# A change to a kernel

A Trainium2 kernel in Tile. Each change is traced through the code before it is run; then its result is given, and at the end why.

## The inputs

From the reference program:

~~~python
D_MODEL = 1024
BATCH = 1
SEQ = 1024
DEPTH = 1
HEAD_DIM = 64
NA_HEADS = 8
NA_WIDTH = NA_HEADS * HEAD_DIM
NA_KH = 8
NA_KW = 16
GRID_W = 64
SWA_Q_HEADS = 8
SWA_KV_HEADS = 2
SWA_WIDTH = SWA_Q_HEADS * HEAD_DIM
SWA_KV_WIDTH = SWA_KV_HEADS * HEAD_DIM
SWA_WINDOW = 128
SWA_BLOCK = 128
ROPE_THETA = 10000.0
MIX_WIDTH = NA_WIDTH + SWA_WIDTH
LN_EPS = 1e-5
MASK_VALUE = -1e30
SECTION_WIDTHS = (NA_WIDTH, NA_WIDTH, NA_WIDTH, NA_WIDTH, SWA_WIDTH, SWA_KV_WIDTH, SWA_KV_WIDTH, SWA_WIDTH)
IN_WIDTH = sum(SECTION_WIDTHS)
SPLIT_POINTS = tuple(sum(SECTION_WIDTHS[:i + 1]) for i in range(len(SECTION_WIDTHS) - 1))
DEEPNORM_ALPHA = (2.0 * DEPTH) ** 0.25
DEEPNORM_BETA = (8.0 * DEPTH) ** -0.25
kernel_name = "hymba_natten_swa_deepnorm_encoder"
_drawn_inputs = setup_inputs
def setup_inputs(seed: int = 0) -> dict:
    key = jax.random.key(seed)
    k_x, k_in, k_rpb, k_sink, k_out, k_g, k_b = jax.random.split(key, 7)
    x = jax.random.normal(k_x, (BATCH, SEQ, D_MODEL), jnp.float32)
    col_scale = jnp.concatenate([
        jnp.ones((2 * NA_WIDTH,), jnp.float32),
        jnp.full((NA_WIDTH,), DEEPNORM_BETA, jnp.float32),
        jnp.ones((NA_WIDTH + SWA_WIDTH + SWA_KV_WIDTH,), jnp.float32),
        jnp.full((SWA_KV_WIDTH,), DEEPNORM_BETA, jnp.float32),
        jnp.ones((SWA_WIDTH,), jnp.float32),
    ])
    w_in = jax.random.normal(k_in, (DEPTH, D_MODEL, IN_WIDTH), jnp.float32) * (D_MODEL ** -0.5) * col_scale
    rel_pos_bias = 0.02 * jax.random.normal(k_rpb, (DEPTH, NA_HEADS, 2 * NA_KH - 1, 2 * NA_KW - 1), jnp.float32)
    sink_logits = 0.5 * jax.random.normal(k_sink, (DEPTH, SWA_Q_HEADS), jnp.float32)
    w_out = jax.random.normal(k_out, (DEPTH, MIX_WIDTH, D_MODEL), jnp.float32) * (MIX_WIDTH ** -0.5) * DEEPNORM_BETA
    ln_gain = 1.0 + 0.02 * jax.random.normal(k_g, (DEPTH, D_MODEL), jnp.float32)
    ln_bias = 0.02 * jax.random.normal(k_b, (DEPTH, D_MODEL), jnp.float32)
    return {"x": x, "w_in": w_in, "rel_pos_bias": rel_pos_bias, "sink_logits": sink_logits,
            "w_out": w_out, "ln_gain": ln_gain, "ln_bias": ln_bias}
def setup_inputs(seed=0):
    import zlib
    import numpy as np
    out = dict(_drawn_inputs(seed))
    spreads = {}
    factors = {'rel_pos_bias': 64.0, 'sink_logits': 64.0, 'ln_gain': 7.316, 'ln_bias': 7.415}
    for name, (base, spread) in spreads.items():
        noise = np.random.default_rng([zlib.crc32(name.encode()), seed]).standard_normal(out[name].shape)
        drawn = base * np.exp(spread * noise) if base else spread * noise
        out[name] = __import__('jax').numpy.asarray(drawn.astype(out[name].dtype))
    for name, factor in factors.items():
        out[name] = (out[name] * factor).astype(out[name].dtype)
    return out
~~~

## The kernel

This version passes the check below. Parts that the changes do not touch are left out, as marked.

~~~python
from contextlib import ExitStack
import concourse.bass as bass
import concourse.tile as tile
from concourse import mybir
from concourse.masks import make_identity
F32 = mybir.dt.float32
F32R = mybir.dt.float32r
F16 = mybir.dt.float16
I32 = mybir.dt.int32
BF16 = mybir.dt.bfloat16
AF = mybir.ActivationFunctionType
ALU = mybir.AluOpType
S = 1024
D = 1024
HD = 64
GW = 64
ROWS = 16
KT = D // 128
ALPHA = 2.0 ** 0.25
EPS = 1e-5
NEG = -1e30
PSCALE = 2.0 ** 14
QSCALE = 2.0 ** -15
LTT, LPP, BP, BH, BR, ND, NA, NX, F1 = 1, 6, 2, 9, 5, 1, 1, 6, 0.2
NSPLIT, NP = 6, 2
ORDER = ["zb0", "z0", "zb1", "kb", "qb0", "z1", "qb1", "zb2", "qb2", "k0", "qb3", "zb3", "q0", "k1", "q1",
         "k2", "q2", "z2", "k3", "q3", "z3"]
NPRO = 6
NS = 21 - NPRO
ZPRO = (0, 1, 2, 5)
ZSUM = (1, 5, 11, 14)
NR = 8
FILL = ORDER[NPRO:]
FILL_AT = [0, 8, 17, 25, 33, 41, 49, 57, 66, 74, 81, 89, 97, 105, 112, 121, 123.5, 126, 128, 131, 136]
ZTAG = {"z3": "zv", "zb3": "zc", "z2": "zs", "zb1": "zd", "zb2": "ze"}
X1AT = 4
Z3_END = 119
WIN_AT = [186, 202, 218, 234]
VA_AT = [46, 49, 52, 55]
VA_STEP = [(0, 1, 1), (0, 1, 3), (1, 0, 1), (1, 0, 3)]
WO_TAG = ("wor", "wor", "raw", "raw") + ("wr",) * 5 + ("wor", "wor", "raw", "raw", "raw", "wr", "wr")
M_AT = [105, 112, 118, 120]
WO_PRE = (9, 10, 12, 13, 14, 15)
WO_MAX = 56
EO = (4, 5, 6, 7, 0, 1, 2, 3)
WO_AT = [67, 71, 75, 79, 128, 129, 130, 131]
WO_LD = [18, 22, 26, 30, 36, 39, 42, 45, 48, 112, 116, 33, 130, 130]
WIN0 = (0, 8, 24, 40)
WINW = (24, 32, 32, 24)
NROW = (11, 12)
NKEY = tuple(12 * w for w in WINW)
BOFF = (0, 23 * WINW[0], 23 * WINW[0], 23 * (WINW[0] + WINW[1]))
BTOT = 23 * (WINW[0] + WINW[1] + WINW[3])
ROPE_PERM = list(range(0, 16)) + list(range(32, 48)) + list(range(16, 32)) + list(range(48, 64))
SWAP = list(range(16, 32)) + list(range(0, 16))
def hybrid_block(ctx, tc, xT, x, wt, wv, wo, bias, sink, gain, lbias, cos, sin, bmask, out):
    nc = tc.nc
    PS = bass.MemoryType.PSUM
    const = ctx.enter_context(tc.tile_pool(name="const", bufs=1))
    big = ctx.enter_context(tc.tile_pool(name="big", bufs=8))
    wp = ctx.enter_context(tc.tile_pool(name="wp", bufs=3))
    zp = ctx.enter_context(tc.tile_pool(name="zp", bufs=1))
    dram = ctx.enter_context(tc.tile_pool(name="dram", bufs=1, space=bass.MemoryType.DRAM))
    ps2 = ctx.enter_context(tc.tile_pool(name="ps2", bufs=2, space=PS))
    ps1 = ctx.enter_context(tc.tile_pool(name="ps1", bufs=1, space=PS))
    def bank(tag):
        bufs = {"pj": 2, "s": 4, "t": 2}[tag]
        return (ps1 if bufs == 1 else ps2).tile([128, 512], F32, tag=tag, name=f"ps_{tag}", bufs=bufs)
    vd = dram.tile([4, S, 256], F16, name="vd")
    vwin = [dram.tile([4, ROWS, WINW[b] * 256], F16, name=f"vwin{b}") for b in range(4)]
    taken = [0]
    def big_tile(name, shape=(128, 2, 512), dt=F32R):
        n = taken[0]
        taken[0] += 1
        tag = "big" if n < 8 or 16 <= n < 24 or n >= 32 + NS else "big2"
        return big.tile(list(shape), dt, tag=tag, name=name)
    xh, xl, x16h, x16l = {}, {}, {}, {}
    for half in range(2):
# ... lines 79 to 82 left out
    def zslot(name, tag="z"):
        return zp.tile([128, S], F32, tag=tag, name=name, bufs=3 if tag == "z" else 1)
    identf = const.tile([128, 128], F32, name="identf")
    make_identity(nc, identf)
    vb = zp.tile([128, 8, 2, 2, HD], F16, tag="zv", name="vb", bufs=1)
    vsc = const.tile([128, 1], F32, name="vsc")
    vrs = const.tile([128, 1], F32, name="vrs")
    vscb = const.tile([128, 2], F32, name="vscb")
    invt = const.tile([128, 2], F32, name="invt")
    NT = len(ORDER)
    xsc = const.tile([128, 1], F32, name="xsc")
    xrs = const.tile([128, 1], F32, name="xrs")
    NW = NPRO + 1
    wm = const.tile([128, 2 * NPRO + NS], F32, name="wm")
    wg = const.tile([128, NW], F32, name="wg")
    wsc = const.tile([128, NW], F32, name="wsc")
    inv = const.tile([128, NW], F32, name="inv")
    sg = const.tile([128, 3], F32, name="sg")
    cs = const.tile([128, 2, 128], F32, name="cs")
    zc = const.tile([128, 4], F32, name="zc")
    zg = const.tile([128, 1], F32, name="zg")
    msc = const.tile([128, 1], F32, name="msc")
    zcol = const.tile([128, 3], F32, name="zcol")
    wom = const.tile([128, 16], F32, name="wom")
    wog = const.tile([128, 1], F32, name="wog")
    wos = const.tile([128, 1], F32, name="wos")
    oinv = const.tile([128, 1], F32, name="oinv")
    rsg = const.tile([128, 1], F32, name="rsg")
    junk = zp.tile([128, 2048], BF16, tag="ze", name="junk", bufs=1)
    ones = const.tile([128, 128], BF16, name="ones")
    bm = const.tile([128, 384], F32, name="bm")
    sk = const.tile([128, 8], F32, name="sk")
    nsk = const.tile([128, 8], F32, name="nsk")
    raws, parts, tiles = {}, {}, {}
    def stk(kind):
        if kind == "q":
            return tiles["kq"].tile([128, S], F16, tag="qs", name="qs", bufs=4)
        return tiles["kq"].tile([128, S], F16, tag="ks", name="ks", bufs=8)
    ENG = ("act", "dve", "pool", "sp")
    queues = {e: [] for e in ENG}
    clock = {"step": None}
    class Op:
        def __init__(self, eng, fn, deps, prio):
            self.eng, self.fn, self.deps, self.step = eng, fn, [d for d in deps if d is not None], None
            self.prio, self.born, self.lag = prio, clock["step"], 2 if eng == "sp" else 0
        def emit(self):
            self.fn()
            self.step = -1 if clock["step"] is None else clock["step"]
    def enq(eng, fn, *deps, prio=1, after=0):
        op = Op(eng, fn, deps, prio)
        if clock["step"] is not None:
            queues[eng].append(op)
        elif after:
            events.setdefault(ran[0] + after, []).append(op.emit)
        else:
            op.emit()
        return op
    ran, events = [0], {}
    def pop(eng, n, top=1):
        q = queues[eng]
        ready = [op for op in q if op.prio <= top and all(d.step is not None and d.step + d.lag < clock["step"] for d in op.deps)]
        for op in sorted(ready, key=lambda op: op.prio)[:n]:
            q.remove(op)
            op.emit()
    def need(*ops):
        for op in ops:
            if op.step is None:
                need(*op.deps)
                queues[op.eng].remove(op)
                op.emit()
    NH = 2 * len(ORDER)
    NL = NH - 2 * NR
    def w_load(m):
        if m < NL:
            raw = wp.tile([128, 4, 128], F32, tag="wr", name=f"wr{m}", bufs=5)
            nc.sync.dma_start(raw, wt[m // 2, m % 2])
            raws[m] = raw
    def w_split(m):
        if m >= NH:
            return
        def hi():
            h = wp.tile([128, 4, 128], F16, tag="wh", name=f"wh{m}", bufs=4)
            l = wp.tile([128, 4, 128], F16, tag="wl", name=f"wl{m}", bufs=4)
            parts[m] = (h, l)
            nc.scalar.activation(h, raws[m], AF.Copy, scale=scale)
        def lo():
            h, l = parts[m]
            raw = raws.pop(m)
            nc.gpsimd.tensor_scalar(raw, raw, scale, 1.0, op0=ALU.mult, op1=ALU.mult)
            nc.gpsimd.tensor_sub(l, raw, h)
        g = min(m // 2, NPRO)
        scale = wsc[:, g:g + 1]
        o = enq("act", hi, load_ops.get(("w", m)), prio=0.5)
        o = enq("pool", lo, o, prio=0.5)
        w_ops[m] = o
        if m + 5 < NL:
            load_ops["w", m + 5] = enq("sp", lambda: w_load(m + 5), o)
    w_ops, stk_ops, load_ops = {}, {}, {}
    def w_scan(m):
        if m // 2 in ZPRO:
            nc.vector.tensor_reduce(cs[:, m % 2, :], raws[m].rearrange("p k c -> p c k"), axis=mybir.AxisListType.X,
                                    op=ALU.add, apply_absolute_value=True)
            return
        nc.scalar.activation(junk[:, :512], raws[m].rearrange("p k c -> p (k c)"), AF.Abs, accum_out=wm[:, m:m + 1])
    def w_scale(n):
        g, v = wg[:, n:n + 1], inv[:, n:n + 1]
        c, m = (2 * n, 2) if n < NPRO else (2 * NPRO, NS)
        ps = bank("t")
        if n in ZPRO:
            m = 128
            for i in range(2):
                nc.tensor.matmul(ps[:, :m], ones, cs[:, i, :].bitcast(BF16)[:, 1::2], start=(i == 0), stop=(i == 1))
        else:
            nc.tensor.matmul(ps[:, :m], ones, wm.bitcast(BF16)[:, 2 * c + 1:2 * (c + m):2], start=True, stop=True)
        nc.vector.tensor_reduce(g, ps[:, :m], axis=mybir.AxisListType.X, op=ALU.max if n >= NPRO or n in ZPRO else ALU.add)
        nc.vector.tensor_scalar_max(g, g, 2.0 ** -30)
        nc.vector.tensor_scalar(v.bitcast(I32), g.bitcast(I32), 0x7F800000, None, op0=ALU.bitwise_and)
        nc.vector.tensor_scalar(wsc[:, n:n + 1].bitcast(I32), v.bitcast(I32), 0x7F800000, None, op0=ALU.bitwise_xor)
        nc.vector.tensor_scalar(v, v, xrs, 0.5, op0=ALU.mult, op1=ALU.mult)
        nk, nq = ORDER.index("kb"), ORDER.index("qb0")
        if n >= NPRO - 1:
            i = n - NPRO + 1
            nc.vector.tensor_scalar(vscb[:, i:i + 1], v, vsc, 0.5, op0=ALU.mult, op1=ALU.mult)
            nc.vector.tensor_scalar_mul(invt[:, i:i + 1], v, 0.5)
        if n == NPRO:
            for i, (a, b) in enumerate(((nk, nq), (nk, NPRO), (NPRO, NPRO))):
                nc.vector.tensor_scalar(sg[:, i:i + 1], inv[:, a:a + 1], inv[:, b:b + 1], -0.125 / QSCALE ** 2,
                                        op0=ALU.mult, op1=ALU.mult)
            nc.vector.reciprocal(rsg, sg[:, 2:3])
    stks = {}
    def own(kind, p, j):
        if (kind, p, j) not in stks:
            stks[kind, p, j] = stk(kind)
        return stks[kind, p, j]
    def split_hl(h, l, src, scaled, eng):
        def hi():
            if scaled:
                nc.scalar.activation(h(), src, AF.Copy, scale=QSCALE)
            else:
                nc.scalar.copy(h(), src)
        def lo():
            if scaled:
                nc.vector.scalar_tensor_tensor(l(), src, QSCALE, h(), op0=ALU.mult, op1=ALU.subtract)
            else:
                (nc.gpsimd if eng == "pool" else nc.vector).tensor_sub(l(), src, h())
        return hi, lo
    def split_q(p, half, src, dep=None):
        sl = slice(512 * half, 512 * half + 512)
        ops = []
        prio = 0 if dep is None else 1
        eng = "pool" if dep and clock["step"] is not None else "dve"
        for j in range(2):
            a, o = slice(64 * j, 64 * j + 64), slice(64 - 64 * j, 128 - 64 * j)
# ... lines 236 to 238 left out
            ops.append(enq(eng, lo, o1, prio=prio, after=32 if dep else 0))
            stk_ops.setdefault((p, j, half), []).append(ops[-1])
        return ops
    def split_k(p, half, src, dep=None):
        sl = slice(512 * half, 512 * half + 512)
        ops = []
        prio = 0 if dep is None else 1
        eng = "pool" if dep and clock["step"] is not None else "dve"
        for j in range(2):
            a, o = slice(64 * j, 64 * j + 64), slice(64 - 64 * j, 128 - 64 * j)
            hi, lo = split_hl(lambda j=j, a=a: own("kh", p, j)[a, sl], lambda j=j, a=a: own("kl", p, j)[a, sl],
                              src[a], dep is None, eng)
            def dup_(w, j=j, a=a, o=o):
                t = own(w, p, j)
                nc.gpsimd.tensor_copy(t[o, sl], t[a, sl])
# ... lines 254 to 260 left out
    def rope(ps, half):
        live = clock["step"] is not None
        sl = slice(512 * half, 512 * half + 512)
        eng, mul = ("pool", nc.gpsimd) if live else ("dve", nc.vector)
        raw = tiles["ap"].tile([128, 512], F32, tag="va", name="rp_raw", bufs=6)
        sw = tiles["ap"].tile([128, 512], F32, tag="va", name="rp_sw", bufs=6)
        o1 = enq("act", lambda: nc.scalar.activation(raw, ps, AF.Copy, scale=QSCALE), prio=0)
        o2 = enq("dve", lambda: nc.vector.stream_shuffle(sw, raw, SWAP), o1, after=2)
        o3 = enq(eng, lambda: mul.tensor_mul(raw, raw, tiles["cos"][:, sl]), o2, after=3)
        o4 = enq(eng, lambda: mul.tensor_mul(sw, sw, tiles["sin"][:, sl]), o2, after=3)
        o5 = enq(eng, lambda: mul.tensor_add(raw, raw, sw), o3, o4, after=4)
        return raw, o1, o5
    def evac(name, half, ps):
        sl = slice(512 * half, 512 * half + 512)
        kind = name.rstrip("0123")
        p = int(name[-1]) if name[-1].isdigit() else 0
        n = ORDER.index(name)
        if kind in ("kb", "qb"):
            raw, o1, o5 = rope(ps, half)
# ... lines 280 to 289 left out
        if half == 0:
            zt[e] = zslot(f"z{e}", ZTAG.get(name, "z"))
        if name in ORDER[:3]:
            nc.scalar.activation(zt[e][:, sl], ps, AF.Silu, scale=inv[:, n:n + 1])
            return []
        half_inv = invt[:, 0:1] if n < NPRO else invt[:, 1:2]
        o = enq("act", lambda: nc.scalar.activation(zt[e][:, sl], ps, AF.Tanh, scale=half_inv), prio=0)
        o2 = enq("dve", lambda: nc.vector.scalar_tensor_tensor(
            zt[e][:, sl], zt[e][:, sl], 1.0, ps, op0=ALU.add, op1=ALU.mult), o, prio=0)
        stk_ops.setdefault(name, []).append(o2)
        return [o2]
    def z_col(e):
        i = 0 if e in (4, 0, 5) else 1 if e == 1 else 2
        return zcol[:, i:i + 1]
    groups = []
    def new_group():
        if len(groups) >= 2:
            need(*groups[-2])
        return bank("pj")
    def project(name):
        n = ORDER.index(name)
        w_split(2 * n + 2)
        for half in range(2):
            ps = new_group()
            for k in range(KT):
                if k % 4 == 0:
                    need(w_ops[2 * n + k // 4])
                h, l = parts[2 * n + k // 4]
                if n + 2 < NPRO and half == 0 and k == 4:
                    w_scan(2 * n + 4)
                if n + 2 < NPRO and half == 1 and k == 0:
                    w_scan(2 * n + 5)
                if half == 0 and k == 4:
                    w_split(2 * n + 3)
                if n + 2 < NPRO and half == 1 and k == 6:
                    w_scale(n + 2)
                for i, (a, b) in enumerate(((h, x16h), (h, x16l), (l, x16h))):
                    mv = b[half, k]
                    if name[0] == "q" and name[1] != "b":
                        mv = mv.rearrange("p (r b c) -> p b r c", b=4, r=8)
                    nc.tensor.matmul(ps, a[:, k % 4, :], mv,
                                     start=(k == 0 and i == 0), stop=(k == KT - 1 and i == 2))
                    if not (k == KT - 1 and i == 2):
                        yield
            groups.append(evac(name, half, ps))
            yield
    fill = []
    def run_to(c):
        while ran[0] < c:
            pump(1)
            ran[0] += 1
            for fn in events.pop(ran[0], ()):
                fn()
    def pump(n):
        while n > 0 and fill:
            try:
                next(fill[0])
                n -= 1
            except StopIteration:
                fill.pop(0)
    WO_SEQ = [(e, a) for a in range(2) for e in EO[:4]] + [(e, a) for e in EO[4:] for a in range(2)]
    wo_raw = {}
    wo_junk = wp.tile([128, 512], BF16, name="wo_junk", bufs=1)
    def wo_scan(n):
        nc.scalar.activation(wo_junk, wo_raw[n], AF.Abs, accum_out=wom[:, n:n + 1])
    ordered = ExitStack()
    with ExitStack() as vctx:
        vp = vctx.enter_context(tc.tile_pool(name="vp", bufs=2))
        vw = vctx.enter_context(tc.tile_pool(name="vw", bufs=1))
        wvh, wvl = [], []
        warm = vp.tile([128, 128], F16, name="warm", bufs=1)
        nc.vector.memset(warm, 0.0)
        ps = bank("t")
        for _ in range(27):
            nc.tensor.matmul(ps[:, :128], warm, warm, start=True, stop=True)
        nc.vector.memset(ones, 2.0 ** -13)
        def load_x(half, k, cuts=(0, 512)):
            raw = vp.tile([128, 512], F32, tag="xr", name="xraw", bufs=4)
            for q, a, b in zip((nc.scalar, nc.sync) if len(cuts) == 3 else (nc.sync,), cuts, cuts[1:]):
                q.dma_start(raw[:, a:b], xT[half, k, :, a:b])
                yield
            for a, b in zip(cuts, cuts[1:]):
                (nc.scalar.copy if len(cuts) == 2 else nc.vector.tensor_copy)(xh[half, k][:, a:b], raw[:, a:b])
                yield
            for a, b in zip(cuts, cuts[1:]):
                nc.vector.tensor_sub(xl[half, k][:, a:b], raw[:, a:b], xh[half, k][:, a:b].bitcast(F32))
                yield
        def load_wv(k, cuts=(0, 640)):
            raw = vp.tile([128, 640], F32, tag="wvr", name="wvraw", bufs=3)
# ... lines 379 to 381 left out
            h = vw.tile([128, 640], F32R, name=f"wvh{k}")
            l = vw.tile([128, 640], F32R, name=f"wvl{k}")
# ... lines 384 to 391 left out
        def interleave(*gens):
            gens = list(gens)
            while gens:
                gens = [g for g in gens if next(g, g) is not g]
        def v_mms(ps, t, a, k, passes=(0, 1, 2)):
            ts = slice(128 * (t % 4), 128 * (t % 4) + 128)
            cs = slice(320 * a, 320 * a + 320)
            for i in passes:
                lh, rh = ((xh, wvh), (xl, wvh), (xh, wvl))[i]
                nc.tensor.matmul(ps[:, :320], lh[t // 4, k][:, ts], rh[k][:, cs],
                                 start=(k == 0 and i == 0), stop=(k == KT - 1 and i == 2))
        AXX = mybir.AxisListType.X
        xm = const.tile([128, 16], F32, name="xm")
        gm = const.tile([128, 1], F32, name="gm")
        def x_max(half, k):
            i = 8 * half + k
            nc.vector.tensor_reduce(xm[:, i:i + 1], xh[half, k].bitcast(F32), axis=AXX, op=ALU.max,
                                    apply_absolute_value=True)
        staged = [0]
        def stage(name):
            tag = ("xr", "xr", "xr", "xr", "wvr", "wvr", "wvr", "vt", "vt", "vt")[staged[0] % 10]
            staged[0] += 1
            if tag == "xr":
                return vp.tile([128, 512], F32, tag="xr", name=name, bufs=4)
            return vp.tile([128, 640], F32, tag=tag, name=name, bufs=3)[:, :512]
        def x_scale():
            ps = bank("t")
            nc.tensor.transpose(ps[:, :128], gm.to_broadcast([128, 128]), identf)
            nc.vector.tensor_reduce(gm, ps[:, :128], axis=AXX, op=ALU.max)
            nc.vector.tensor_scalar_max(gm, gm, 2.0 ** -16)
            nc.vector.tensor_scalar(xrs.bitcast(I32), gm.bitcast(I32), 0x7F800000, None, op0=ALU.bitwise_and)
            nc.vector.tensor_scalar_mul(xrs, xrs, 2.0 ** -14)
            nc.vector.reciprocal(xsc, xrs)
        x2raw = {}
        x2 = [(h, k) for h in range(2) for k in range(KT)]
        def x2_load(j):
            if j < len(x2):
                x2raw[j] = stage("xraw2")
                nc.sync.dma_start(x2raw[j], xT[x2[j]])
        def x16_part(j):
# ... lines 432 to 442 left out
            else:
                nc.vector.scalar_tensor_tensor(l, raw, xsc, h, op0=ALU.mult, op1=ALU.subtract)
        v32 = [vw.tile([128, 640], F32, name=f"v32_{t}") for t in range(8)]
        vm = vw.tile([128, 8], F32, name="vm")
        def v_out(ps, t, a):
            cs = slice(320 * a, 320 * a + 320)
            nc.scalar.copy(v32[t][:, cs], ps[:, :320])
        def v_max(t):
            nc.vector.tensor_reduce(vm[:, t:t + 1], v32[t], axis=AXX, op=ALU.max, apply_absolute_value=True)
        tags = ("pj", "pj", "s", "s", "t", "t", "s", "s")
        banks = [bank(t) for t in tags]
        ordered.enter_context(tc.manual_schedule())
        first = load_wv(0, (0, 320, 640)), load_x(0, 0, (0, 256, 512))
# ... lines 456 to 475 left out
        nc.sync.dma_start(sk, sink)
        for nm, src, tag in (("cos", cos, "zc"), ("sin", sin, "zs")):
            tiles[nm] = zslot(nm, tag)
            nc.sync.dma_start(tiles[nm], src)
# ... lines 480 to 483 left out
        for k in range(KT):
            x_max(1, k)
        nc.vector.tensor_reduce(gm, xm, axis=AXX, op=ALU.max)
        for i in range(8):
            if i in (0, 1):
                w_scan(2 * i)
                w_scan(2 * i + 1)
            if i == 5:
                nc.vector.tensor_scalar_mul(nsk, sk, -1.0)
            ps = bank(tags[i])
            for k in range(KT):
                v_mms(ps, 4 + i // 2, i % 2, k)
                if i == 1 and k == 2:
                    x_scale()
                if i in (2, 3) and k == 4:
                    w_scale(i - 2)
            if 1 <= i < 5:
                for j in range(4 * (i - 1), 4 * (i - 1) + 4):
                    x16_part(j)
                    x2_load(j + 10)
            v_out(ps, 4 + i // 2, i % 2)
# ... lines 505 to 510 left out
        vg = const.tile([128, 1], F32, name="vg")
        def v_scale():
            nc.vector.tensor_reduce(vg, vm, axis=AXX, op=ALU.max)
            ps = bank("s")
            nc.tensor.transpose(ps[:, :128], vg.to_broadcast([128, 128]), identf)
            nc.vector.tensor_reduce(vg, ps[:, :128], axis=AXX, op=ALU.max)
            nc.vector.tensor_scalar_max(vg, vg, 2.0 ** -60)
            nc.vector.tensor_scalar(vsc.bitcast(I32), vg.bitcast(I32), 0x7F800000, None, op0=ALU.bitwise_and)
            nc.vector.tensor_scalar_mul(vsc, vsc, 2.0 ** -14)
            nc.vector.reciprocal(vrs, vsc)
            nc.vector.tensor_scalar_mul(vsc, vsc, 1.0 / PSCALE)
        vts = {}
        def v_part(t):
            if t > 0:
                vt, v3 = vts.pop(t - 1)
                nc.vector.scalar_tensor_tensor(vt[:, :, 1, :], v3, vrs, vt[:, :, 0, :], op0=ALU.mult, op1=ALU.subtract)
                nc.vector.tensor_copy(vb[:, t - 1], vt[:, 8:10])
                nc.sync.dma_start(
                    vd[:, 128 * (t - 1):128 * t, :].rearrange("q p e -> p q e"),
                    vt[:, 0:8].rearrange("p (q h) i e -> p q (h i e)", h=2))
            if t < 8:
                vt = vp.tile([128, 10, 2, HD], F16, tag=("vt", "wvr")[t % 2], name=f"vt{t}", bufs=3)
                v3 = v32[t].rearrange("p (h e) -> p h e", e=HD)
                nc.scalar.activation(vt[:, :, 0, :], v3, AF.Copy, scale=vrs)
                vts[t] = vt, v3
        sums = {}
        def sum_load(i):
            if i < NS:
                sums[i] = big_tile(f"ws{i}", (128, 2, 4, 128), F32)
                nc.sync.dma_start(sums[i], wt[NPRO + i].rearrange("h p k c -> p h k c"))
        def sum_w(i):
            t, c = sums[i].rearrange("p h k c -> p (h k c)"), 2 * NPRO + i
            if i >= NS - NR:
                for h in range(2):
                    raws[2 * (NPRO + i) + h] = sums[i][:, h]
            if i not in ZSUM:
                nc.scalar.activation(junk[:, :1024], t, AF.Abs, accum_out=wm[:, c:c + 1])
            else:
                nc.vector.tensor_reduce(cs[:, 0, :], sums[i].rearrange("p h k c -> p c (h k)"), axis=AXX, op=ALU.add,
                                        apply_absolute_value=True)
                nc.vector.tensor_reduce(wm[:, c:c + 1], cs[:, 0, :], axis=AXX, op=ALU.add)
                ps = bank("t")
                nc.tensor.matmul(ps[:, :128], ones, cs[:, 0, :].bitcast(BF16)[:, 1::2], start=True, stop=True)
                j = ZSUM.index(i)
                nc.vector.tensor_reduce(zc[:, j:j + 1], ps[:, :128], axis=AXX, op=ALU.max)
            sum_load(i + 4)
        def at(c, fn, *a):
            events.setdefault(c, []).append(lambda: fn(*a))
        def m_scale():
            nc.vector.tensor_reduce(zg, zc, axis=AXX, op=ALU.max)
            for n in ZPRO:
                nc.vector.tensor_max(zg, zg, wg[:, n:n + 1])
            nc.vector.tensor_scalar_max(zg, zg, 2.0 ** -30)
            nc.vector.tensor_mul(zg, zg, gm)
            nc.vector.tensor_mul(zg, zg, vg)
            nc.vector.tensor_scalar_mul(zg, zg, 2.0 ** 13 / 60000.0)
            nc.vector.reciprocal(msc, zg)
            for i, t in enumerate((vsc, vscb[:, 0:1], vscb[:, 1:2])):
                nc.vector.tensor_mul(zcol[:, i:i + 1], t, msc)
        def wo_pre_load(i):
            if i < len(WO_PRE):
                n = WO_PRE[i]
                e, a = WO_SEQ[n]
                wo_raw[n] = wp.tile([128, 512], F32, tag="wos", name=f"wos{n}", bufs=3)
                nc.sync.dma_start(wo_raw[n], wo[e, :, 512 * a:512 * a + 512])
        def wo_pre(i):
            wo_scan(WO_PRE[i])
            wo_raw.pop(WO_PRE[i])
            wo_pre_load(i + 3)
        at(16, v_scale)
        at(226, m_scale)
        for i in range(3):
            at(172, wo_pre_load, i)
        for i in range(len(WO_PRE)):
            at(204 + 13 * i, wo_pre, i)
        for t in range(9):
            at(30 + 8 * t, v_part, t)
        for i in range(4):
            sum_load(i)
        for i in range(NS):
            at(14 + 14 * i, sum_w, i)
        at(219, w_scale, NPRO)
        fill.extend(project(n) for n in ORDER[:NPRO])
        run_to(100)
    rawp = ctx.enter_context(tc.tile_pool(name="rawp", bufs=3, reuse_waits="tile"))
    actx = ExitStack()
    tiles["kq"] = actx.enter_context(tc.tile_pool(name="kq", bufs=4, reuse_waits="tile"))
    ap = actx.enter_context(tc.tile_pool(name="ap", bufs=3, reuse_waits="tile"))
    tiles["ap"] = ap
    va = {}
    def window(b):
        bulk["last"] = bulk["step"]
        nc.sync.dma_start(vwin[b], vd.rearrange("q (r c) e -> q r (c e)", c=GW)[
            :, :, 256 * WIN0[b]:256 * (WIN0[b] + WINW[b])])
    def gather_v(p, b):
        w = WINW[b]
        t = ap.tile([128, 4, 256], F16, tag="va", name=f"va{p}_{b}", bufs=6)
        bulk["last"] = bulk["step"]
        nc.sync.dma_start(t[:4 * w], vwin[b][p].rearrange("(g i) (c e) -> (i c) g e", g=4, e=256))
        va[p, b] = t
    def unit_list():
        us = []
        for p in range(4):
            for j in range(2):
                for i in range(8):
                    us.append(("b", p, j, i, i % 2 == 1))
        for p in range(4):
            for j in range(2):
                for b in range(4):
                    for half in range(2):
                        us.append(("a", p, j, (b, half), half == 1))
        return us
    units = unit_list()
    split = [ap.tile([128, 3, 2, 128], F16, name=f"split{i}", bufs=1) for i in range(NSPLIT)]
    sns = [ap.tile([128, 388], F32, name=f"sn{i}", bufs=1) for i in range(2)]
    for t in split:
        nc.gpsimd.memset(t, 0.0)
    LD = 7
# ... lines 629 to 631 left out
    def geom(u):
        g, p, j, t, _ = u
        if g == "a":
            b, half = t
            w = WINW[b]
            return NKEY[b], [4 * w] * 3
        lo, hi = max(t - 1, 0), min(t + 2, 8)
        return 128 * (hi - lo), [128] * (hi - lo)
    def stage_load(u, i):
        g, p, j, t, _ = u
        n, _c = geom(u)
        if g == "a":
            b, half = t
            if half == 0 and b != 2:
                bulk["last"] = clock["step"] + 1
                bt = ap.tile([128, 23 * WINW[1]], F32, tag="bs", name="bias", bufs=BR)
# ... lines 648 to 657 left out
    def stage_qk(u):
        g, p, j, t, _ = u
        n, _c = geom(u)
        ps = bank("s")
# ... lines 662 to 687 left out
        nm = ap.tile([128, 1], F32, tag="nm", name="nm", bufs=6)
# ... lines 689 to 694 left out
    def stage_exp(u):
        n, _c = geom(u)
        m = n + 1 if u[0] == "b" else n
        sn, nm = st.pop((u, "sn")), st.pop((u, "nm"))
        pt = st.pop((u, "ps"))
        k = units.index(u) % 4
        if k == 0:
            st["sm"] = ap.tile([128, 4], F32, tag="sm", name="sm", bufs=4)
        sm = st["sm"]
        st[units.index(u) // 4, "sm"] = sm
        nc.scalar.activation(pt[:, :m], sn[:, :m], AF.Exp, bias=nm, scale=-1.0, accum_out=sm[:, k:k + 1])
        st[u, "p"] = pt
    def stage_tr(u):
        g, p, j, t, _ = u
        n, ch = geom(u)
        pt = st.pop((u, "p"))
        c, m = ch[0], len(ch)
        hl = split[units.index(u) % NSPLIT]
        src = pt[:, :n].rearrange("p (k c) -> p k c", c=c)
        nc.scalar.activation(hl[:, :m, 0, :c], src, AF.Copy, scale=PSCALE)
        nc.vector.scalar_tensor_tensor(hl[:, :m, 1, :c], src, PSCALE, hl[:, :m, 0, :c],
                                       op0=ALU.mult, op1=ALU.subtract)
        tr = ap.tile([128, 6, 128], F16, tag="tr", name="tr", bufs=BH)
        nc.sync.dma_start(tr[:, :2 * m, :], hl[:, :m].rearrange("p k i c -> p (k i c)"), transpose=True)
        st[u, "tr"] = tr
    def quad(q):
        g, p, j, t, _ = units[4 * q]
        return g, p, j, t // 4 if g == "b" else t[0] // 2
    def stage_pv(q):
        ps = st[q, "o"] = bank("t")
# ... lines 725 to 741 left out
    def stage_on(q):
        g, p, j, h = quad(q)
        ps = st.pop((q, "o"))
        ri = ap.tile([128, 4], F32, tag="ri", name="ri", bufs=4)
        nc.vector.reciprocal(ri, st.pop((q, "sm")))
        if j == 0:
            on[g, p, h] = ap.tile([128, 4, 2, HD], F32, tag="on", name="on", bufs=2)
        nc.vector.tensor_mul(on[g, p, h][:, :, j, :], ps[:, :4 * HD].rearrange("p (m e) -> p m e", e=HD),
                             ri.unsqueeze(2).to_broadcast([128, 4, HD]))
    def stage_ot(q):
        g, p, j, h = quad(q)
        if j == 0:
            return
        need(*stk_ops.get(f"zb{p}" if g == "b" else f"z{p}", ()))
        ps = bank("t")
        o = on.pop((g, p, h))
        for i in range(4):
            nc.tensor.transpose(ps[:, 128 * i:128 * i + 128], o[:, i].rearrange("p h e -> p (h e)"), identf)
        if g == "b":
            z = zt[4 + p][:, 512 * h:512 * h + 512]
            nc.vector.scalar_tensor_tensor(z, ps, z_col(4 + p), z, op0=ALU.mult, op1=ALU.mult)
        else:
            for i in range(2):
                b = 2 * h + i
                z = zt[p].rearrange("p (r c) -> p r c", c=GW)[:, :, 16 * b:16 * b + 16]
                src = ps[:, 256 * i:256 * i + 256].rearrange("p (r c) -> p r c", c=16)
                nc.vector.scalar_tensor_tensor(z, src, z_col(p), z, op0=ALU.mult, op1=ALU.mult)
    for b in range(4):
        at(WIN_AT[b], window, b)
    run_to(48 * NPRO)
    fill.extend(project(n) for n in FILL)
    FILL_N = [48] * len(FILL) + [9, 9, 6, 12, 24]
    pumped = [0]
    def pump_to(u):
        n = 0
        for k, c in enumerate(FILL_N):
            u0, u1 = FILL_AT[k], FILL_AT[k + 1]
            n += int(c * min(max((u - u0) / (u1 - u0), 0), 1))
        pump(n - pumped[0])
        pumped[0] = max(n, pumped[0])
    mh, ml = {}, {}
    def m_alloc(e, pool):
        if pool is big:
            t = big_tile(f"m{e}", (128, 2, S), F16)
        else:
            t = pool.tile([128, 2, S], F16, tag="m", name=f"m{e}", bufs=4)
        mh[e], ml[e] = t[:, 0, :], t[:, 1, :]
    def m_split(e, sl, hi, lo):
        hi(mh[e][:, sl], zt[e][:, sl])
        lo(ml[e][:, sl], zt[e][:, sl], mh[e][:, sl])
    wo_parts, wo_pair = {}, [None]
    def wo_max():
        nc.vector.tensor_reduce(wog, wom, axis=mybir.AxisListType.X, op=ALU.max)
    def wo_turn():
        ps = bank("t")
        nc.tensor.transpose(ps[:, :128], wog.to_broadcast([128, 128]), identf)
        wo_parts["max"] = ps
    def wo_scale():
        nc.vector.tensor_reduce(wog, wo_parts.pop("max")[:, :128], axis=mybir.AxisListType.X, op=ALU.max)
        nc.vector.tensor_scalar_max(wog, wog, 2.0 ** -30)
        nc.vector.tensor_scalar(wog.bitcast(I32), wog.bitcast(I32), 0x7F800000, None, op0=ALU.bitwise_and)
        nc.vector.reciprocal(wos, wog)
        nc.vector.tensor_scalar_mul(wos, wos, 2.0 ** 14)
        nc.vector.tensor_scalar(oinv, zg, wog, 2.0 ** -14 / ALPHA, op0=ALU.mult, op1=ALU.mult)
    def wo_load(n):
        if n < 16:
            tag = WO_TAG[n]
            pool, bufs = (rawp, 3) if tag == "raw" else (wp, {"wr": 5, "wor": 2}[tag])
            raw = pool.tile([128, 512], F32, tag=tag, name=f"wor{n}", bufs=bufs)
            e, a = WO_SEQ[n]
            nc.sync.dma_start(raw, wo[e, :, 512 * a:512 * a + 512])
            wo_raw[n] = raw
    wo_ops = {}
    def wo_split(n):
        def hi():
            if n < 8:
                if n % 2 == 0:
                    wo_pair[0] = big_tile(f"wo{n}", (128, 2, 2, 512), F16)
                t = wo_pair[0][:, n % 2]
            else:
                t = tiles["fp"].tile([128, 2, 512], F16, tag="wo", name=f"wo{n}", bufs=8)
            wo_parts[n] = [t[:, 0, :], t[:, 1, :]]
            nc.scalar.activation(wo_parts[n][0], wo_raw[n], AF.Copy, scale=wos)
        def lo():
            h, l = wo_parts[n]
            raw = wo_raw.pop(n)
            if q == "dve":
                nc.vector.scalar_tensor_tensor(l, raw, wos, h, op0=ALU.mult, op1=ALU.subtract)
            else:
                nc.gpsimd.tensor_scalar(raw, raw, wos, 1.0, op0=ALU.mult, op1=ALU.mult)
                nc.gpsimd.tensor_sub(l, raw, h)
        q = "dve" if n % 3 == 2 else "pool"
        o = enq("act", hi, load_ops.get(("wo", n)))
        o = enq(q, lo, o)
        wo_ops[n] = o
# ... lines 837 to 839 left out
    def m_queue(e):
        m_alloc(e, big)
        m_ops[e] = []
        for h in (slice(0, 512), slice(512, S)):
            o = enq("act", lambda h=h: nc.scalar.copy(mh[e][:, h], zt[e][:, h]))
            m_ops[e].append(enq("pool", lambda h=h: nc.gpsimd.tensor_sub(
                ml[e][:, h], zt[e][:, h], mh[e][:, h]), o))
    LT, LP = LTT, LPP
    LO = LP + 4
    Q30 = LP + 3 + 4 * (len(units) // 4 - 2)
    NU = len(units)
    def out_mms(t, a, ps, es, c=None):
        w = 512 if c is None else 256
        o = 0 if c is None else 256 * c
        ts, cs = slice(128 * t, 128 * t + 128), slice(o, o + w)
        ps = ps[:, o:o + w]
        for e in es:
            n = WO_SEQ.index((e, a))
            if n in wo_ops:
                need(wo_ops[n], *m_ops.get(e, ()))
            woh, wol = wo_parts[n]
            for i, (lh, rh) in enumerate(((mh[e], woh), (mh[e], wol), (ml[e], woh))):
# ... lines 862 to 865 left out
    def out_head(ts, es, tag):
        for t in ts:
            if tag == "pj":
                obank[t, 0] = new_group()
                groups.append([])
            elif tag is not None:
                obank[t, 0] = bank(tag)
        for e in es:
            for t in ts:
                yield from out_mms(t, 0, obank[t, 0], [e])
    def final():
        actx.close()
        fp = ctx.enter_context(tc.tile_pool(name="fp", bufs=2, reuse_waits="tile"))
        eps = fp.tile([128, 1], F32, name="eps", bufs=1)
# ... lines 880 to 893 left out
        def x_load(t):
            if t < 8:
                xrs[t] = fp.tile([128, D], F32, tag="xr", name="xr", bufs=NX)
                nc.sync.dma_start(xrs[t], x[t])
        def residual(t, a, ps, c=None):
            if a == 0:
                stats[t] = fp.tile([128, 4, 6], F32, tag="stats", name="stats")
            for k in range(2) if t == 7 and c is None else (c,):
                w = 512 if k is None else 256
                o = 0 if k is None else 256 * k
                xv = xrs[t][:, 512 * a + o:512 * a + o + w]
                nc.vector.scalar_tensor_tensor(xv, ps[:, o:o + w], oinv, xv, op0=ALU.mult, op1=ALU.add)
                nc.vector.bn_stats(stats[t][:, a if k is None else 2 * a + k, :], xv)
        def row_stats(t):
            mv = fp.tile([128, 2], F32, tag="mv", name="mv")
            nc.vector.bn_aggr(mv, stats[t][:, :4 if t == 7 else 2, :])
            sd = fp.tile([128, 1], F32, tag="sd", name="sd")
            nc.scalar.activation(sd, mv[:, 1:2], AF.Sqrt, bias=eps, scale=ALPHA ** 2)
            return mv, sd
        def row_scale(mv, sd):
            rstd = fp.tile([128, 1], F32, tag="rstd", name="rstd")
            nc.vector.reciprocal(rstd, sd)
            nmr = fp.tile([128, 1], F32, tag="nmr", name="nmr")
            nc.vector.scalar_tensor_tensor(nmr, mv[:, 0:1], -1.0, rstd, op0=ALU.mult, op1=ALU.mult)
            return rstd, nmr
# ... lines 919 to 948 left out
        def finish(t, a, ps):
            residual(t, a, ps)
            halves.setdefault(t, set()).add(a)
            for n in range(normed[0], t + 1):
                if n < 7 and len(halves.get(n, ())) == 2:
                    norm(n)
                    x_load(n + NX)
                    normed[0] += 1
# ... lines 957 to 970 left out
        ps = bank(next(tags))
# ... lines 972 to 983 left out
    def gain_load():
        gain_tile.append(zslot("gb"))
        nc.sync.dma_start(gain_tile[0], gain.partition_broadcast(128))
    clock["step"] = 0
    scan_ops = []
    for i in range(-LD, NU + LO):
# ... lines 990 to 996 left out
        if i in VA_AT:
            gather_v(0, VA_AT.index(i))
        for n in range(len(WO_LD)):
            if WO_LD[n] == i:
                load_ops["wo", n] = enq("sp", lambda n=n: wo_load(n), wo_ops.get({9: 0, 10: 1, 12: 2, 13: 3}.get(n)),
                                        w_ops.get(17 + n if 4 <= n <= 8 else None))
                if n not in WO_PRE:
                    scan_ops.append(enq("act", lambda n=n: wo_scan(n), load_ops["wo", n]))
        if i == WO_MAX:
            need(*scan_ops)
            wo_max()
        for n in range(len(WO_AT)):
            if WO_AT[n] == i:
                wo_split(n)
        if i == 131:
            enq("sp", gain_load, *m_ops[4])
        if i in M_AT:
            m_queue(4 + M_AT.index(i))
        if bulk["last"] != i or (queues["sp"] and i - queues["sp"][0].born > 2):
            pop("sp", 1 if i < 118 else 3)
        if i < NU:
            u = units[i]
# ... lines 1019 to 1024 left out
        if i >= Q30 + 2:
            q, m = (NU // 4 - 2, i - Q30 - 2) if i < Q30 + 4 else divmod(i - LP - 3, 4)
        elif i >= Q30:
            q, m = -1, 0
        if m == 0 and 0 <= q - 1 < NU // 4:
            stage_ot(q - 1)
        if m == 0 and 0 <= q < NU // 4:
            stage_pv(q)
        if i > Z3_END:
            pop("dve", 1, 0)
        if 0 <= i - LT < NU:
            stage_tr(units[i - LT])
        if i == WO_MAX + 2:
            wo_turn()
        if i == WO_MAX + 3:
            wo_scale()
        pump_to(i + F1)
        if 0 <= q < NU // 4:
            g, p, j, h = quad(q)
            if g == "a" and p < 3 and (j, h, m) in VA_STEP:
                gather_v(p + 1, VA_STEP.index((j, h, m)))
        if m == 1 and 0 <= q < NU // 4:
            stage_on(q)
        pop("dve", ND if i < M_AT[1] else 2)
        if i < NU:
            stage_exp(units[i])
        pop("act", NA if i < M_AT[0] and len(queues["act"]) < 5 else 2)
        pop("pool", NP)
        pump_to(i + 1)
    pump(10 ** 6)
# ... lines 1055 to 1058 left out
def _host(inputs):
# ... lines 1060 to 1082 left out
    for half in range(2):
        for b in (0, 1, 3):
            r, c = rr + 8 * half, cc + 16 * b
            kr = np.repeat(np.arange(NROW[half]) + 4 * half, WINW[b])
            kc = np.tile(np.arange(WINW[b]) + WIN0[b], NROW[half])
# ... lines 1088 to 1101 left out
    sg = np.tile(np.repeat([-1.0, 1.0], 16), 2)
    arr["cos"] = np.tile(c[f], (2, 1)).astype(np.float32)
    arr["sin"] = np.tile(s[f] * sg[:, None], (2, 1)).astype(np.float32)
# ... lines 1105 to 1107 left out
_NAMES = ["xT", "x", "wt", "wv", "wo", "bias", "sink", "gain", "lbias", "cos", "sin", "bmask"]
def kernel(**inputs):
# ... lines 1110 to 1114 left out
    for name in _NAMES:
        a = host[name]
        arrays[f"in_{name}"] = a
        args.append(nc.dram_tensor(f"in_{name}", a.shape, mybir.dt.from_np(a.dtype), kind="ExternalInput").ap())
    o = nc.dram_tensor("out_0", (1024, 1024), F32, kind="ExternalOutput").ap()
# ... lines 1120 to 1124 left out
~~~

## The check

Each version is built for the chip and then run in the instruction-level simulator with its race detector on. The run must end, and the outputs must be finite and agree with the reference within bounds. A version can fail by a data race, a semaphore race, a deadlock, NaN or inf, wrong values, a read of memory that it has not written, or a refusal by the build. The simulator fills memory that was never written with NaN and refuses most reads of bytes that still belong to an earlier tile. Tile gives a tile its slot at its first write; tiles of one tag take their slots in the order in which the code first writes them, while other ready work may be reordered; a deadlock over slots is found when the kernel is built.

## Change 1, to the kernel above

~~~diff
--- before.py
+++ after.py
@@ -29,6 +29,7 @@
 NS = 21 - NPRO
 ZPRO = (0, 1, 2, 5)
 ZSUM = (1, 5, 11, 14)
+DSUM = (4, 7)
 NR = 8
 FILL = ORDER[NPRO:]
 FILL_AT = [0, 8, 17, 25, 33, 41, 49, 57, 66, 74, 81, 89, 97, 105, 112, 121, 123.5, 126, 128, 131, 136]
@@ -41,7 +42,7 @@
 WO_TAG = ("wor", "wor", "raw", "raw") + ("wr",) * 5 + ("wor", "wor", "raw", "raw", "raw", "wr", "wr")
 M_AT = [105, 112, 118, 120]
 WO_PRE = (9, 10, 12, 13, 14, 15)
-WO_MAX = 56
+WO_MAX = 53
 EO = (4, 5, 6, 7, 0, 1, 2, 3)
 WO_AT = [67, 71, 75, 79, 128, 129, 130, 131]
 WO_LD = [18, 22, 26, 30, 36, 39, 42, 45, 48, 112, 116, 33, 130, 130]
@@ -98,7 +99,7 @@
     wsc = const.tile([128, NW], F32, name="wsc")
     inv = const.tile([128, NW], F32, name="inv")
     sg = const.tile([128, 3], F32, name="sg")
-    cs = const.tile([128, 2, 128], F32, name="cs")
+    cs = const.tile([128, 4, 128], BF16, name="cs")
     zc = const.tile([128, 4], F32, name="zc")
     zg = const.tile([128, 1], F32, name="zg")
     msc = const.tile([128, 1], F32, name="msc")
@@ -178,20 +179,29 @@
         if m + 5 < NL:
             load_ops["w", m + 5] = enq("sp", lambda: w_load(m + 5), o)
     w_ops, stk_ops, load_ops = {}, {}, {}
+    scrap = wp.tile([128, S], BF16, name="scrap", bufs=1)
+    zabs = {}
+    def z_abs(n):
+        return junk[:, S * (zabs[n] % 2):S * (zabs[n] % 2) + S]
     def w_scan(m):
+        out = scrap[:, :512]
         if m // 2 in ZPRO:
-            nc.vector.tensor_reduce(cs[:, m % 2, :], raws[m].rearrange("p k c -> p c k"), axis=mybir.AxisListType.X,
-                                    op=ALU.add, apply_absolute_value=True)
-            return
-        nc.scalar.activation(junk[:, :512], raws[m].rearrange("p k c -> p (k c)"), AF.Abs, accum_out=wm[:, m:m + 1])
+            zabs.setdefault(m // 2, len(zabs))
+            out = z_abs(m // 2)[:, 512 * (m % 2):512 * (m % 2) + 512]
+        nc.scalar.activation(out, raws[m].rearrange("p k c -> p (k c)"), AF.Abs, accum_out=wm[:, m:m + 1])
+    def z_tree(n):
+        if n in zabs:
+            a = z_abs(n).rearrange("p (k c) -> p k c", c=128)
+            nc.vector.tensor_add(a[:, 0:4], a[:, 0:4], a[:, 4:8])
+            nc.vector.tensor_add(a[:, 0:2], a[:, 0:2], a[:, 2:4])
+            nc.vector.tensor_add(cs[:, zabs[n] % 4], a[:, 0], a[:, 1])
     def w_scale(n):
         g, v = wg[:, n:n + 1], inv[:, n:n + 1]
         c, m = (2 * n, 2) if n < NPRO else (2 * NPRO, NS)
         ps = bank("t")
         if n in ZPRO:
             m = 128
-            for i in range(2):
-                nc.tensor.matmul(ps[:, :m], ones, cs[:, i, :].bitcast(BF16)[:, 1::2], start=(i == 0), stop=(i == 1))
+            nc.tensor.matmul(ps[:, :m], ones, cs[:, zabs[n] % 4], start=True, stop=True)
         else:
             nc.tensor.matmul(ps[:, :m], ones, wm.bitcast(BF16)[:, 2 * c + 1:2 * (c + m):2], start=True, stop=True)
         nc.vector.tensor_reduce(g, ps[:, :m], axis=mybir.AxisListType.X, op=ALU.max if n >= NPRO or n in ZPRO else ALU.add)
@@ -321,7 +331,9 @@
                     w_scan(2 * n + 5)
                 if half == 0 and k == 4:
                     w_split(2 * n + 3)
-                if n + 2 < NPRO and half == 1 and k == 6:
+                if n + 2 < NPRO and half == 1 and k == 3:
+                    z_tree(n + 2)
+                if n + 2 < NPRO and half == 1 and k == 7:
                     w_scale(n + 2)
                 for i, (a, b) in enumerate(((h, x16h), (h, x16l), (l, x16h))):
                     mv = b[half, k]
@@ -349,9 +361,8 @@
                 fill.pop(0)
     WO_SEQ = [(e, a) for a in range(2) for e in EO[:4]] + [(e, a) for e in EO[4:] for a in range(2)]
     wo_raw = {}
-    wo_junk = wp.tile([128, 512], BF16, name="wo_junk", bufs=1)
     def wo_scan(n):
-        nc.scalar.activation(wo_junk, wo_raw[n], AF.Abs, accum_out=wom[:, n:n + 1])
+        nc.scalar.activation(scrap[:, :512], wo_raw[n], AF.Abs, accum_out=wom[:, n:n + 1])
     ordered = ExitStack()
     with ExitStack() as vctx:
         vp = vctx.enter_context(tc.tile_pool(name="vp", bufs=2))
@@ -495,6 +506,8 @@
                 v_mms(ps, 4 + i // 2, i % 2, k)
                 if i == 1 and k == 2:
                     x_scale()
+                if i in (1, 2) and k == 4:
+                    z_tree(i - 1)
                 if i in (2, 3) and k == 4:
                     w_scale(i - 2)
             if 1 <= i < 5:
@@ -538,21 +551,27 @@
             if i < NS:
                 sums[i] = big_tile(f"ws{i}", (128, 2, 4, 128), F32)
                 nc.sync.dma_start(sums[i], wt[NPRO + i].rearrange("h p k c -> p h k c"))
+        zps = {}
+        def z_sum(n):
+            zps[n] = bank("t")
+            nc.tensor.matmul(zps[n][:, :128], ones, cs[:, zabs[n] % 4], start=True, stop=True)
+        def z_max(n):
+            nc.vector.tensor_reduce(zc[:, zabs[n] % 4:zabs[n] % 4 + 1], zps.pop(n)[:, :128], axis=AXX, op=ALU.max)
         def sum_w(i):
             t, c = sums[i].rearrange("p h k c -> p (h k c)"), 2 * NPRO + i
             if i >= NS - NR:
                 for h in range(2):
                     raws[2 * (NPRO + i) + h] = sums[i][:, h]
-            if i not in ZSUM:
-                nc.scalar.activation(junk[:, :1024], t, AF.Abs, accum_out=wm[:, c:c + 1])
+            if i in DSUM:
+                nc.vector.tensor_reduce(wm[:, c:c + 1], t, axis=AXX, op=ALU.add, apply_absolute_value=True)
+            elif i in ZSUM:
+                n = NPRO + i
+                zabs[n] = len(zabs)
+                nc.scalar.activation(z_abs(n), t, AF.Abs, accum_out=wm[:, c:c + 1])
+                for d, fn in ((23, z_tree), (47, z_sum), (51, z_max)):
+                    at(ran[0] + d, fn, n)
             else:
-                nc.vector.tensor_reduce(cs[:, 0, :], sums[i].rearrange("p h k c -> p c (h k)"), axis=AXX, op=ALU.add,
-                                        apply_absolute_value=True)
-                nc.vector.tensor_reduce(wm[:, c:c + 1], cs[:, 0, :], axis=AXX, op=ALU.add)
-                ps = bank("t")
-                nc.tensor.matmul(ps[:, :128], ones, cs[:, 0, :].bitcast(BF16)[:, 1::2], start=True, stop=True)
-                j = ZSUM.index(i)
-                nc.vector.tensor_reduce(zc[:, j:j + 1], ps[:, :128], axis=AXX, op=ALU.max)
+                nc.scalar.activation(scrap, t, AF.Abs, accum_out=wm[:, c:c + 1])
             sum_load(i + 4)
         def at(c, fn, *a):
             events.setdefault(c, []).append(lambda: fn(*a))
@@ -578,17 +597,17 @@
             wo_raw.pop(WO_PRE[i])
             wo_pre_load(i + 3)
         at(16, v_scale)
-        at(226, m_scale)
+        at(256, m_scale)
         for i in range(3):
-            at(172, wo_pre_load, i)
+            at(200, wo_pre_load, i)
         for i in range(len(WO_PRE)):
-            at(204 + 13 * i, wo_pre, i)
+            at(231 + 10 * i, wo_pre, i)
         for t in range(9):
             at(30 + 8 * t, v_part, t)
         for i in range(4):
             sum_load(i)
         for i in range(NS):
-            at(14 + 14 * i, sum_w, i)
+            at(14 + 14 * i, sum_w, {13: 14, 14: 13}.get(i, i))
         at(219, w_scale, NPRO)
         fill.extend(project(n) for n in ORDER[:NPRO])
         run_to(100)
@@ -796,13 +815,16 @@
         ps = bank("t")
         nc.tensor.transpose(ps[:, :128], wog.to_broadcast([128, 128]), identf)
         wo_parts["max"] = ps
-    def wo_scale():
-        nc.vector.tensor_reduce(wog, wo_parts.pop("max")[:, :128], axis=mybir.AxisListType.X, op=ALU.max)
-        nc.vector.tensor_scalar_max(wog, wog, 2.0 ** -30)
-        nc.vector.tensor_scalar(wog.bitcast(I32), wog.bitcast(I32), 0x7F800000, None, op0=ALU.bitwise_and)
-        nc.vector.reciprocal(wos, wog)
-        nc.vector.tensor_scalar_mul(wos, wos, 2.0 ** 14)
-        nc.vector.tensor_scalar(oinv, zg, wog, 2.0 ** -14 / ALPHA, op0=ALU.mult, op1=ALU.mult)
+    def wo_scale(i):
+        if i == 0:
+            nc.vector.tensor_reduce(wog, wo_parts.pop("max")[:, :128], axis=mybir.AxisListType.X, op=ALU.max)
+            nc.vector.tensor_scalar_max(wog, wog, 2.0 ** -30)
+        elif i == 1:
+            nc.vector.tensor_scalar(wog.bitcast(I32), wog.bitcast(I32), 0x7F800000, None, op0=ALU.bitwise_and)
+            nc.vector.reciprocal(wos, wog)
+        else:
+            nc.vector.tensor_scalar_mul(wos, wos, 2.0 ** 14)
+            nc.vector.tensor_scalar(oinv, zg, wog, 2.0 ** -14 / ALPHA, op0=ALU.mult, op1=ALU.mult)
     def wo_load(n):
         if n < 16:
             tag = WO_TAG[n]
@@ -1034,10 +1056,10 @@
             pop("dve", 1, 0)
         if 0 <= i - LT < NU:
             stage_tr(units[i - LT])
-        if i == WO_MAX + 2:
+        if i == WO_MAX + 9:
             wo_turn()
-        if i == WO_MAX + 3:
-            wo_scale()
+        if WO_MAX + 10 <= i < WO_MAX + 13:
+            wo_scale(i - WO_MAX - 10)
         pump_to(i + F1)
         if 0 <= q < NU // 4:
             g, p, j, h = quad(q)
~~~

### Trace

1. The hunks in order.
- `DSUM = (4, 7)` is new. `WO_MAX` goes from 56 to 53.
- `cs` becomes [128, 4, 128] BF16, 1024 bytes per partition as before.
- `scrap` ([128, 1024] BF16) is added. `zabs` numbers the z weights; `z_abs(n)` picks a half of `junk` by `zabs[n] % 2`.
- `w_scan` runs on ScalarE for every weight. `z_tree` folds on VectorE into a slot of `cs`. `w_scale` does one matmul from that slot.
- In `project`, `z_tree` goes at k == 3 and `w_scale` moves from k == 6 to 7. `wo_junk` is replaced by `scrap`.
- The V loop gets `z_tree(i - 1)` at i = 1, 2.
- `z_sum` and `z_max` are new. `sum_w` branches over `DSUM`, `ZSUM` and the rest, and the z work is deferred by events.
- Event times move: `m_scale` to 256, `wo_pre_load` to 200, `wo_pre` to 231 + 10i. Items 13 and 14 of `sum_w` swap.
- `wo_scale` is cut into three parts, and `wo_turn` moves to WO_MAX + 9.

2. Sizes. `junk` has 2048 columns, and `S * (zabs[n] % 2) + S` is at most 2048. `scrap[:, :512]` and `scrap` fit 1024 columns. The growth is 1 KiB per partition net, so a space sum is skipped.

3. Legality. The `z_tree` adds read and write BF16 in SBUF on VectorE, with two inputs starting at partition 0. The matmul takes BF16 `ones` and BF16 `cs` [128, 128] into 128 fp32 columns of one bank, with `start=True, stop=True`. The `DSUM` reduce takes fp32 [128, 1024] into one fp32 column. These operands meet the stated rules.

4. Is `zabs[n]` set before `z_tree(n)` uses it? For n = 0, `w_scan(0)` and `w_scan(1)` run at i = 0, and the tree at i = 1. For n = 1 the scans run at i = 1 and the tree at i = 2, k = 4; `w_scale(i - 2)` follows at i = 2 and 3. At i = 2, k = 4, `z_tree(1)` stands before `w_scale(0)`, whose tree ran one trip earlier. In `project`, `if n in zabs` skips n = 3 and 4, which use `wm`. Writers precede readers.

5. Order of numbering over time. `project` has 2 x 8 x 3 = 48 yields per name. `w_scan(2 * n + 4)` comes at half 0, k = 4, so about 12 steps into a name.
- Before the fill: zabs[0] = 0, zabs[1] = 1.
- Name 0, about step 12: n = 2 gets 2.
- `sum_w(1)` at 14 + 14 = 28: NPRO + 1 = 7 gets `len(zabs)` = 3.
- `sum_w(5)` at 84: 11 gets 4.
- Name 3, about step 144 + 12 = 156: `w_scan(10)` has m // 2 = 5, so 5 gets 5.
- `sum_w(11)` at 168: 17 gets 6.
- The slot for position 13, at 196, calls `sum_w(14)`: 20 gets 7.
The eight numbers alternate between ZPRO and ZSUM members and do not place the ZSUM members at 4 to 7.

6. Are the halves of `junk` reused too early? Half 1: n = 7 written at 28, tree at 51; n = 5 written at 156 to 168, tree at about 177; n = 20 written at 196, tree at 219. Half 0: n = 2 written at about 12 and 24, tree at about 33; n = 11 at 84, tree at 107; n = 17 at 168, tree at 191. Each tree precedes the next writer in code order, and Tile tracks such WAR dependencies.

7. Slots of `cs`, by `% 4`: 7 in slot 3 (matmul at 75), 11 in slot 0 (tree 107, matmul 131), 5 in slot 1 (matmul at about 189), 17 in slot 2 (191, 215), 20 in slot 3 (219, 243). No slot is refilled before its matmul.

8. Columns of `zc`. The sole printed writer is now `nc.vector.tensor_reduce(zc[:, zabs[n] % 4:zabs[n] % 4 + 1], ...)` in `z_max`. It is scheduled only from the `ZSUM` branch, so for n = 7, 11, 17, 20. The numbers 3, 4, 6, 7 give columns 3, 0, 2, 3. Could column 1 come from n = 5? `w_scale(5)` reduces into `g`, a column of `wg`, not into `zc`. Column 1 therefore has no writer, and column 3 is written twice (steps 79 and 247). The removed line used `j = ZSUM.index(i)`, which filled 0 to 3.

9. Who reads it? `m_scale` at 256 does `nc.vector.tensor_reduce(zg, zc, axis=AXX, op=ALU.max)` over all four columns. `zc` is a `const` tile with bufs=1, and no printed line clears it. The left-out setup lines cannot be seen, but the printed code before the change filled every column through `j` and gave no reason for a clear. So the reduce reads [128, 1] fp32 that was never written, which the simulator fills with NaN. From there `zg` would pass to `msc`, `zcol` and `oinv`, hence every output row.

10. Could an earlier event fail first? `w_scale(NPRO)` at 219 reads `wm` columns 12 to 26. The fifteen `sum_w` calls run at 14 to 210 and write each column through `accum_out` or the reduce, the swapped pair at 196 and 210. `sums[14]` is loaded by `sum_w(10)` at 154 and `sums[13]` by `sum_w(9)` at 140, so the swap finds both.

11. The tag "t" has two banks. `z_sum` takes one at 75 and `z_max` reads it at 79; the others run 131 to 135, 215 to 219 and 243 to 247. `w_scale(NPRO)` at 219 may take the other bank, and its reader is emitted in the same call. No ring of waits forms.

12. The `wo` chain. The last `wo_pre` is at 231 + 50 = 281, below `run_to(48 * NPRO)` = 288. At i = 53 `need(*scan_ops)` covers loads from `WO_LD` up to 48. `wo_turn` runs at 62 and `wo_scale` at 63, 64 and 65, before the first `wo_split` at 67. Steps 62 and 63 have the same remainder mod 4 as the former 58 and 59, so the bank stands in the same place among `stage_pv` and `stage_ot`. `oinv` reads `zg`, already set at 256 of the fill. That part holds.

13. Weighing. One fault is found, and it does not hang on a schedule: column 1 of `zc` is read without a writer. The overwritten column 3 loses one bound, which is a lesser consequence. The forecast is a read of unwritten memory in `m_scale`; the same read could be reported as the NaN it brings in.

Verdict before the run: it reads memory that it has not written, or goes out of bounds (chance of passing: 5 in 100).

### Result

The version read memory that it had not written, or went out of bounds.

~~~text
RuntimeError: Attempt to read data for sbuf tensor zc_114 (id: 36) accessed memory that's partially uninitialized
~~~

## Trying a fix

Steps 8 and 9 found this: `zc_114` is the tile `zc`, whose column 1 no printed line writes before `m_scale` reduces all four. A repair can give each `ZSUM` weight its own column; the position in `ZSUM` does, whatever the numbering. No other printed line repeats the slip.

~~~diff
--- before.py
+++ after.py
@@ -557,5 +557,6 @@
             nc.tensor.matmul(zps[n][:, :128], ones, cs[:, zabs[n] % 4], start=True, stop=True)
         def z_max(n):
-            nc.vector.tensor_reduce(zc[:, zabs[n] % 4:zabs[n] % 4 + 1], zps.pop(n)[:, :128], axis=AXX, op=ALU.max)
+            j = ZSUM.index(n - NPRO)
+            nc.vector.tensor_reduce(zc[:, j:j + 1], zps.pop(n)[:, :128], axis=AXX, op=ALU.max)
         def sum_w(i):
             t, c = sums[i].rearrange("p h k c -> p (h k c)"), 2 * NPRO + i
~~~

For n = 7, 11, 17, 20 the index n - NPRO is 1, 5, 11, 14, so columns 0 to 3 are each written once, the last at step 247, before `m_scale` at 256. No space or instruction is added. The slots of `cs` and halves of `junk` keep their `zabs` numbers, whose reuse steps 6 and 7 cleared. What remains is a second fault later in the kernel, in left-out lines or the `wo` timing; that seems unlikely. Chance of passing: 88 in 100.

The patched version passed the check.

The run confirms that the four `zc` columns are now all written before `m_scale`, and that no later fault stops the kernel; the patched version was not run on a chip. The patch cures the fault: each `ZSUM` weight has its own column again. It adds no order and gives up nothing of the change; the `zabs` numbers still choose the `cs` slots and `junk` halves. No other printed place needs mending.

## Why change 1 failed

The rule that unwritten memory may as a rule not be read comes from the stated check. Before the change `j = ZSUM.index(i)` protected these lines: it gave each weight a column of its own, whatever else was counted. No chip run is shown; there the maximum would also range over whatever bytes column 1 held, and a leftover larger than the true maximum would enter `zg`, from which `msc` and `oinv` are computed.

The trace in hindsight. Step 8 decided it, and step 9 names the reader. The numbering in step 5 recounts correctly, but "The eight numbers alternate between ZPRO and ZSUM members" is false: the order is three ZPRO (0, 1, 2), two ZSUM (7, 11), one ZPRO (5), two ZSUM (17, 20). Step 9 inferred from the earlier code that left-out lines do not clear `zc`; the message settles that. The second fault in steps 8 and 13, column 3 written at events 79 and 247, is real and absent from the patched version, where weights 7 and 20 get columns 0 and 3.

To carry over. When a change takes an output column from a counter shared with other users, list the counter's value at each call in execution order and check that the columns written cover all that the later reduce reads.
